# A change to a kernel

A Trainium2 kernel in raw Bass. Each change is traced through the code before it is run; then its result is given, and at the end why.

## The inputs

From the reference program:

~~~python
D_MODEL = 1024
BATCH = 1
SEQ = 1024
DEPTH = 1
N_META = 16
SSD_HEAD_DIM = 64
SSD_INNER = D_MODEL
SSD_HEADS = SSD_INNER // SSD_HEAD_DIM
SSD_GROUPS = 2
SSD_STATE = 128
SSD_CONV = 4
CHUNK = 128
SB_HEAD_DIM = 64
SB_WIDTH = D_MODEL
SB_HEADS = SB_WIDTH // SB_HEAD_DIM
Q_BLOCK = 128
MIX_WIDTH = SSD_INNER + SB_WIDTH
D_FF = 256 * ((8 * D_MODEL // 3 + 255) // 256)
FFN_CONV = 3
EPS = 1e-6
XBC_WIDTH = SSD_INNER + 2 * SSD_GROUPS * SSD_STATE
OFF_Z = 0
OFF_XBC = OFF_Z + SSD_INNER
OFF_DT = OFF_XBC + XBC_WIDTH
OFF_Q = OFF_DT + SSD_HEADS
OFF_K = OFF_Q + SB_WIDTH
OFF_V = OFF_K + SB_WIDTH
IN_COLS = OFF_V + SB_WIDTH
D_MIX = D_MODEL
NORM_EPS = 1e-6
GLA_HEADS = 4
GLA_DK = 64
GLA_DV = 128
GLA_KW = GLA_HEADS * GLA_DK
GLA_VW = GLA_HEADS * GLA_DV
GLA_GATE_RANK = 16
GLA_TAU = 16.0
GLA_CHUNK = 64
RWKV_HEAD = 64
RWKV_W = D_MIX - GLA_VW
RWKV_HEADS = RWKV_W // RWKV_HEAD
RWKV_DECAY_RANK = 64
RWKV_A_RANK = 64
RWKV_GN_EPS = 64e-5
GLA_IN = sum(GLA_SPLITS)
def setup_inputs(seed=0):
    out = dict(first_inputs(seed))
    for name, value in second_inputs(seed + 1).items():
        if name != "x":
            out[name + "_2"] = value
    return out
def setup_inputs(seed=0):
    import zlib
    import numpy as np
    out = dict(_drawn_inputs(seed))
    spreads = {}
    factors = {'ssd_conv_b': 5.757,
     'ffn_conv_b': 8.0,
     'gla_gate_bias_2': 5.15,
     'gla_norm_w_2': 4.399,
     'rwkv_w_up_2': 5.16,
     'rwkv_a0_2': 6.796,
     'rwkv_k_k_2': 15.944,
     'rwkv_k_a_2': 3.761,
     'rwkv_ln_w_2': 4.801,
     'rwkv_ln_b_2': 22.3}
    for name, (base, spread) in spreads.items():
        noise = np.random.default_rng([zlib.crc32(name.encode()), seed]).standard_normal(out[name].shape)
        drawn = base * np.exp(spread * noise) if base else spread * noise
        out[name] = __import__('jax').numpy.asarray(drawn.astype(out[name].dtype))
    for name, factor in factors.items():
        out[name] = (out[name] * factor).astype(out[name].dtype)
    return out
~~~

## The kernel

This version passes the check below. Parts that the changes do not touch are left out, as marked.

~~~python
from contextlib import ExitStack
import math
import concourse.bass as bass
from concourse import mybir
F32 = mybir.dt.float32
F16 = mybir.dt.float16
BF16 = mybir.dt.bfloat16
U32 = mybir.dt.uint32
ALU = mybir.AluOpType
ACT = mybir.ActivationFunctionType
P = 128
D = 1024
DB = D // P
SEQ, META = 1024, 16
T = META + SEQ
BANK = 512
# ... lines 17 to 29 left out
WSCALE = 64.0
SLOTS = 2
F0 = META - 2
FT = (T - F0) // NT
# ... lines 34 to 47 left out
class Phase(ExitStack):
# ... lines 49 to 53 left out
    def semaphore(self, name):
# ... lines 55 to 78 left out
def col(S, name, i=0, n=1):
    at, _ = _COLS[name]
    return S.cols[:, at + i:at + i + n]
def dcol(S, name, b, per=1, j=0):
# ... lines 83 to 86 left out
def linear_buffers(nc, ctx, w, first, kb, tag, side="left", parts=1, raw=None, like=None):
    L = Names()
    L.parts = parts
    L.w, L.first, L.kb, L.fetched, L.slots_cut = w, first, kb, False, 0
    if like is not None and raw is None:
        raw = like.raw
    L.raw = raw if raw is not None else ctx.enter_context(nc.sbuf_tensor(f"wraw_{tag}", [P, SLOTS, kb * P], F32, side=side))
    L.hi = like.hi if like is not None else ctx.enter_context(nc.sbuf_tensor(f"whi_{tag}", [P, SLOTS, kb * P], F16, side=side))
    L.lo = like.lo if like is not None else ctx.enter_context(nc.sbuf_tensor(f"wlo_{tag}", [P, SLOTS, kb * P], F16, side=side))
    L.landed = [ctx.semaphore(f"w_landed{s}_{tag}") for s in range(SLOTS)]
    L.cut = ctx.semaphore(f"w_cut_{tag}")
    L.step = ctx.semaphore(f"w_cut_step_{tag}")
    L.products = ctx.semaphore(f"products_{tag}")
    L.emptied = ctx.semaphore(f"psum_emptied_{tag}")
# ... lines 101 to 104 left out
    L.fetched = True
def stream_weights(sp, L, nb, then=None):
# ... lines 107 to 118 left out
def cut_first(nc, S, pool, L, slots=SLOTS):
    for s in range(L.slots_cut, slots):
        step = Chain(pool, L.step, 2 * s)
# ... lines 122 to 125 left out
    L.slots_cut = slots
# ... lines 127 to 129 left out
        step = Chain(pool, L.step, i * (2 * SLOTS) + 2 * s, alone=S)
# ... lines 131 to 140 left out
def products(nc, pe, L, xs, banks, first, nb, nt=NT, tb=TB, t0=0, after=None, ready=None, between=None):
# ... lines 142 to 186 left out
def fm(ap, nt=NT):
    return ap.rearrange("p (n t) -> p n t", n=nt)
def norm_cut(nc, ctx, tag, src, g, kb, width, hi, lo, side="right"):
    N = Names()
    N.src, N.g, N.kb, N.width, N.hi, N.lo = src, g, kb, width, hi, lo
    N.rs = ctx.enter_context(nc.sbuf_tensor(f"rs_{tag}", [P, width], F32, side=side))
    N.ysd, N.used, N.cut, N.cut_v = (ctx.semaphore(f"{n}_{tag}") for n in ("ys", "y_high", "y_cut", "y_cut_v"))
# ... lines 194 to 203 left out
        dve.wait_ge(N.cut_v, sum(by_vector(a) for a in range(b + 1)))
    elif b >= 0:
        dve.wait_ge(N.cut, sum(not by_vector(a) for a in range(b + 1)))
# ... lines 207 to 229 left out
def start_phase(nc, S, A, L, N, ahead):
    h = S.z[:, :, 0:TW]
    with Phase(nc) as ctx:
        raw = ctx.enter_context(nc.sbuf_tensor("xbc_raw", [P, SLOTS, CONV - 1 + TW], F32))
        acc = ctx.enter_context(nc.sbuf_tensor("xbc_acc", [P, SLOTS, TW], F32))
        sem = lambda n: ctx.semaphore(n)
# ... lines 236 to 244 left out
        (loaded, filled, preset, padded, zeroed, copied, conv, conv_step, silu, squared, added, summed, log, root, evicted) = (sem(n) for n in (
            "params_loaded", "masks_filled", "ones_set", "x_padded", "conv_zeroed", "raw_copied", "conv_done", "conv_step", "silu_done",
            "h_squared", "h_added", "h_summed", "h_log", "h_root", "first_evicted"))
        landed = [sem(f"h_landed{k}") for k in range(DB)]
# ... lines 249 to 478 left out
def ssd_phase(nc, S, L, Lq):
    QUADS, QH = 4, 4
    with Phase(nc) as ctx:
        sb = lambda n, shape: ctx.enter_context(nc.sbuf_tensor(n, shape, F32))
        sem = lambda n: ctx.semaphore(n)
# ... lines 484 to 507 left out
        with nc.Block() as block:
# ... lines 509 to 680 left out
            def _(act):
                def place(g):
                    b, n = g // NT, g % NT
                    act.wait_ge(s_lin, g + 1)
                    nc.scalar.activation(S.z[:, b, n * TB:(n + 1) * TB], lin_ps(g), ACT.Copy, scale=1.0 / WSCALE).then_inc(s_out, 1)
# ... lines 686 to 770 left out
            def _(dve):
# ... lines 772 to 835 left out
                for c in range(NCH):
# ... lines 837 to 847 left out
                    now = gated_by(c - 1)
# ... lines 849 to 878 left out
        self.keys = META + P * self.j
# ... lines 880 to 896 left out
def attention_phase(nc, S, L, Lo, N, qs, ks, v, zacc):
    with Phase(nc) as ctx:
        sem = lambda n: ctx.semaphore(f"att_{n}")
        sb = lambda n, shape, dt=F32: ctx.enter_context(nc.sbuf_tensor(f"att_{n}", shape, dt))
# ... lines 901 to 909 left out
        (s_lin, s_out, s_z, s_keep, s_one, s_scan, s_steps, s_turn, s_copied, s_pv, s_o, s_more, s_stashed) = (sem(n) for n in (
            "lin", "out", "z", "keep", "one", "scan", "v_steps", "turn", "copied", "pv", "o", "more", "stashed"))
# ... lines 912 to 923 left out
        flat = S.ps[:, :, :].rearrange("p a n -> p (a n)")
# ... lines 925 to 945 left out
        with nc.Block() as block:
# ... lines 947 to 1030 left out
            def _(pe):
# ... lines 1032 to 1049 left out
                def scores(n):
# ... lines 1051 to 1055 left out
                    keys = [[x[half(a), t.k0:T] for x in k16[t.p % 2]] for a in range(2)]
# ... lines 1057 to 1113 left out
            def _(act):
                def place(g):
                    b, n = g // NT, g % NT
                    p, kind = b // 3, b % 3
                    w = min(TB, T - n * TB)
                    act.wait_ge(s_lin, g + 1)
                    if kind == 0:
                        if p >= 2:
                            act.wait_ge(s_z, NSTEP * (p - 1))
                        out = (q16[p % 2][0] if p < PAIRS else qs[0])[:, n * TB:n * TB + w]
                    else:
                        if kind == 2 and p >= 1:
                            act.wait_ge(s_steps, p)
                        x = v if kind == 2 else k16[p % 2][0] if p < PAIRS else ks[0]
                        if p == PAIRS:
                            out = x[:, n * TB:n * TB + w]
                    if kind and p < PAIRS:
                        out = backward(x, n)
                    nc.scalar.activation(out, lin_ps(g)[:, 0:w], ACT.Copy, scale=1.0 / WSCALE).then_inc(s_out, 1)
# ... lines 1133 to 1234 left out
            def _(dve):
# ... lines 1236 to 1283 left out
                def scan(n, a):
# ... lines 1285 to 1327 left out
def linear_phase(nc, S, L, xs, nb, out, nt=NT, tb=TB, t0=0, plus=None, after=None, silu=None, norm=None, norm_from=0):
    banks = lambda s: S.ps[:, nt * s:nt * s + nt, :]
# ... lines 1330 to 1415 left out
def link(ctx, tag, w, src, add, hi, lo, post_g, pre_g, buf, r=0):
    C = Names()
    C.w, C.src, C.add, C.hi, C.lo, C.post_g, C.pre_g, C.r = w, src, add, hi, lo, post_g, pre_g, r
    C.buf = buf
    (C.summed, C.ln, C.root, C.made, C.added, C.sq, C.acc, C.x, C.high, C.low) = (
        ctx.semaphore(f"{n}_{tag}") for n in ("summed", "ln", "root", "made", "added", "sq", "acc", "x", "high", "low"))
    return C
def link_root(nc, S, act, C, i, kb):
    act.wait_ge(C.summed, 2 * C.r + i + 1)
    rs = C.buf.rs[i]
    nc.scalar.activation(rs, C.buf.sums(i), ACT.Ln, scale=1.0 / (kb * P), bias=S.eps[:, 0:1]).then_inc(C.ln, 1)
    act.wait_ge(C.ln, 2 * C.r + i + 1)
    nc.scalar.activation(rs, rs, ACT.Exp, scale=-0.5).then_inc(C.root, 1)
# ... lines 1429 to 1458 left out
def link_sum(nc, S, pe, C, i, of=None):
# ... lines 1460 to 1462 left out
def out_phase(nc, S, A, L, Lu, N, y1, early, hs, acc):
    x = S.xhi, S.xlo
    with Phase(nc) as ctx:
        sem = lambda n: ctx.semaphore("o_" + n)
        sb = lambda n, shape: ctx.enter_context(nc.sbuf_tensor("out_" + n, shape, F32))
        ys = sb("y", [P, 4, FW])
        sq, sq2, t, rs, acc2 = sb("sq", [P, NT, FT]), sb("sq2", [P, 2, FT]), sb("t", [P, 4, FT]), sb("rs", [P, 2, FT]), sb("acc2", [P, FT])
        N.y = [ys[:, j, :] for j in range(4)]
        sqz = hs[:, 0:NT, :].rearrange("p a n -> p (a n)")
        s_zsq, s_zacc, s_zsum, s_zln, s_zroot, s_whi, s_cut, s_pr, s_sq, s_acc, s_h = (sem(n) for n in (
# ... lines 1473 to 1487 left out
        buf.rs, buf.sq, buf.acc, buf.t = [rs[:, i, :] for i in range(2)], [sq2[:, i, :] for i in range(2)], acc2[:, :], [t[:, i, :] for i in range(4)]
        buf.sums = lambda i: S.ps[:, 6 + i, 0:FT]
        C = link(ctx, "mix", FT, None, None, None, None, "mix_post_g", "ffn_pre_g", buf)
# ... lines 1491 to 1654 left out
                    nc.vector.scalar_tensor_tensor(part_of("lo", i), raw_of(i), WSCALE, part_of("hi", i), ALU.mult, ALU.subtract).then_inc(s_cut, 1)
# ... lines 1656 to 1719 left out
    hi, lo = (x[:, s, j * P:(j + 1) * P] for x in (L.hi, L.lo))
    xhi, xlo = (x[:, j, F0 + n * FT:F0 + (n + 1) * FT] for x in (S.xhi, S.xlo))
    out = psum_tn(S, s)[:, n, 0:FT]
    nc.tensor.matmul(out, hi, xhi, start=(j == 0), stop=False)
    nc.tensor.matmul(out, hi, xlo, start=False, stop=False)
    return nc.tensor.matmul(out, lo, xhi, start=False, stop=(j == DB - 1))
PLAIN = 4
WINO = FFB - PLAIN
SPLITS = ("A11", "A12", "A22", "S1", "S2", "S3", "S4")
# ... lines 1729 to 1740 left out
def ffn_up_phase(nc, S, L, Ld, hs, ssq, rows, parked_z):
    last, last_x = slice(2 * FT, FW), slice(F0 + 2 * FT, T)
    with Phase(nc) as ctx:
        sb = lambda n, shape=(P, FW), dt=F32: ctx.enter_context(nc.sbuf_tensor(n, list(shape), dt))
        sem = lambda n: ctx.semaphore("ffn_" + n)
        raw, acc = sb("gate_raw"), sb("gate_conv")
# ... lines 1747 to 1754 left out
        s16 = [sb(f"s_{n}", (P, 4, BANK), F16) for n in ("hi", "lo")]
# ... lines 1756 to 1765 left out
        buf.rs, buf.sq, buf.acc = [third(raw, 0), third(raw, 1)], [third(acc, 0), third(acc, 1)], third(raw, 2)
# ... lines 1767 to 1769 left out
        C = link(ctx, "mix_last", FT, lambda k: S.z[:, k, last_x], lambda k: hs[:, k, :], lambda k: S.xhi[:, k, last_x], lambda k: S.xlo[:, k, last_x],
                 "mix_post_g", "ffn_pre_g", buf)
        s_zero, s_raw, s_step, s_conv, s_gelu, s_f, s_fhi, s_flo = (sem(n) for n in ("zero", "raw", "step", "conv", "gelu", "f", "hi", "lo"))
# ... lines 1773 to 1775 left out
        s_hi, s_lo = ({n: sem(f"{n}_{part}") for n in SPLITS} for part in ("hi", "lo"))
# ... lines 1777 to 1790 left out
        with nc.Block() as block:
# ... lines 1792 to 1828 left out
            def _(pool):
                def low_part(b):
                    s = b % SLOTS
                    pool.wait_ge(s_whigh, b - SLOTS + 1)
                    nc.gpsimd.tensor_tensor(L.lo[:, s, :], L.raw[:, s, :], L.hi[:, s, :], ALU.subtract).then_inc(L.cut, 1)
# ... lines 1834 to 2083 left out
            def _(dve):
# ... lines 2085 to 2090 left out
                def t_differences(r):
                    e, j = divmod(r, DB // 2)
                    now = temps_of(r)
# ... lines 2094 to 2204 left out
    buf.rs, buf.acc = [rows[0]] * 2, rows[1]
    buf.sq, buf.t = [rows[2], rows[3]], [rows[4], rows[5], rows[2], rows[3]]
# ... lines 2207 to 2213 left out
def ffn_down_phase(nc, S, A, Lz, Ld, L, down, ssq, parked_h, s_parked_h, parked_z):
    with Phase(nc) as ctx:
        sem = lambda n: ctx.semaphore("d_" + n)
        raw, whi, wlo = (ctx.enter_context(nc.sbuf_tensor(n + "_down", [P, SLOTS, SEQ], dt)) for n, dt in (("raw", F32), ("whi", F16), ("wlo", F16)))
        sq = ctx.enter_context(nc.sbuf_tensor("down_sq", [P, 2, BANK], F32))
        rows = [x[:, :, :].rearrange("p a n -> p (a n)").bitcast(F32) for x in (S.f_hi[1], S.f_lo[1])]
        row = lambda i: rows[i // 3][:, (i % 3) * BANK:(i % 3 + 1) * BANK]
        s_whi, s_cut, s_pr, s_sq, s_acc, s_zb = (sem(n) for n in ("whi", "cut", "products", "sq", "acc", "z_back"))
# ... lines 2222 to 2383 left out
        S.f_hi, S.f_lo = ((kept[i], rest[i], other[i]) for i in range(2))
# ... lines 2385 to 2389 left out
        S.xhi, S.xlo = x
# ... lines 2391 to 2394 left out
SUB = 64
NSUB = SEQ // SUB
NUNIT = SEQ // P
GLA_HEADS = 4
GLA_TAU = 16.0
GLA_DK_SCALE = 64 ** -0.5
GLR, GQ, GK, GV, GG, GLA_B = 0, 1, 3, 5, 9, 13
RWKV_P = 4
RWKV_H = 2 * RWKV_P
MIXED = 12
# ... lines 2405 to 2407 left out
R0, GLA0 = 1, 1 + 3 * RWKV_P
G0 = GLA0 + GLA_B
SECOND_B = G0 + RWKV_P
UNIT0 = GLA0 + GV + GLA_HEADS
# ... lines 2412 to 2414 left out
def second_masks(nc, S, pool, s_set):
    step = Chain(pool, s_set)
# ... lines 2417 to 2421 left out
        last = nc.gpsimd.memset(S.same[half, half], 1.0)
    step(last)
# ... lines 2424 to 2436 stand in the diff
        wa, d = W[:, 6, :], W[:, 7, :]
        kk, a_ = (lambda b: W[:, 8 + b % 2, :]), (lambda b: W[:, 10 + b % 2, :])
        sg, ep, en, em, t, rkr, sq, cum = (W[:, 12 + i, :] for i in range(8))
# ... lines 2440 to 2442 left out
        y = four(flat[:, SUB * SUB:2 * SUB * SUB])
# ... lines 2444 to 2452 left out
        gsq_flat = ssq[:, 0:GLA_HEADS * P]
        gsq = gsq_flat.rearrange("p (h n) -> p h n", n=P)
# ... lines 2455 to 2463 stand in the diff
        s_tp, s_tok, s_gs, s_gam, s_ds, s_st, s_o, s_oc, s_gsq, s_ss, s_ssc = (sem("g" + n) for n in (
            "tp", "tok", "scores", "am", "ds", "st", "o", "oc", "sq", "ss", "ssc"))
        banks = lambda i: S.ps[:, 2 * (i % 2):2 * (i % 2) + 2, :]
# ... lines 2467 to 2478 left out
        units_of = lambda j: (j - UNIT0, j - UNIT0 - 1, j - UNIT0 - 2)
        there = lambda c: 0 <= c < NUNIT
        def place(i):
            if i == 0:
                return wa
            if i < GLA0:
                return ub((i - R0) // 3, (i - R0) % 3)
            if i < G0:
                return W[:, i - GLA0, :]
            return hb(i - G0)
        K_, R_, V_ = range(3)
        with nc.Block() as block:
            @block.sync
            def _(sp):
# ... lines 2493 to 2511 left out
                for i in range(SLOTS, SECOND_B):
                    if i == 2 * SLOTS:
                        sp.wait_ge(C.added, DB)
# ... lines 2515 to 2522 left out
                    if i == 18:
                        sp.wait_ge(s_asb, RWKV_P * 4 * 16)
                        sp.wait_ge(s_parked[RWKV_P - 1], PARKS * 16)
                        sp.dma_start(flat[:, 0:SUB * SUB], D.a.rearrange("c r h n -> (c r h) n")).then_inc(s_at, 16)
                    if i == G0 + 1:
                        sp.wait_ge(s_inv, 1)
                        sp.dma_start(D.y.rearrange("c r h n -> (c r h) n"), flat[:, SUB * SUB:2 * SUB * SUB]).then_inc(s_y, 16)
# ... lines 2530 to 2533 left out
                sp.wait_ge(s_lin, SECOND_B)
                sp.dma_start(first_unit, D.units[0]).then_inc(s_first, 16)
# ... lines 2536 to 2551 stand in the diff
                    if b >= 1:
                        pool.wait_ge(s_parked[b - 1], PARKS * 16)
                    nc.gpsimd.tensor_tensor(kap, kk(b), em, ALU.mult).then_inc(s_pool, 1)
                    if b + 1 < RWKV_P:
                        nc.gpsimd.tensor_tensor(kk(b), kk(b), a_(b), ALU.mult).then_inc(s_pool, 1)
                        pool.wait_ge(s_pool, 2 * b + 2)
                        nc.gpsimd.tensor_tensor(bt, kk(b), en, ALU.mult).then_inc(s_fin, 1)
                    else:
                        pool.wait_ge(s_kn, b + 2)
# ... lines 2561 to 2575 stand in the diff
                    hi, lo = (x[:, i % SLOTS, j * P:(j + 1) * P] for x in (L.hi, L.lo))
                    xhi, xlo = (x[:, j, cols] for x in (S.xhi, S.xlo))
                    out = banks(i)[:, cols.start // BANK, cols.start % BANK:(cols.stop - 1) % BANK + 1]
# ... lines 2579 to 2581 left out
                def narrow(i):
                    pe.wait_ge(L.cut, i + 1)
                    pe.wait_ge(s_out, i - SLOTS + 1)
                    groups = P // GROUP
                    for n in range(2):
                        for j0 in range(0, DB, groups):
                            for w, x in ((L.hi, S.xhi), (L.hi, S.xlo), (L.lo, S.xhi)):
                                for a in range(groups):
                                    j = j0 + a
                                    last = nc.tensor.matmul(banks(i)[a * GROUP:(a + 1) * GROUP, n, :], w[:, i % SLOTS, j * P:j * P + GROUP],
                                                            x[:, j, n * BANK:(n + 1) * BANK], start=(j0 == 0 and w is L.hi and x is S.xhi),
# ... lines 2593 to 2598 stand in the diff
                    pe.wait_ge(L.cut, i + 1)
                    pe.wait_ge(s_out, i - SLOTS + 1)
# ... lines 2601 to 2605 left out
                    last.then_inc(s_lin, 1)
                def first_linears():
# ... lines 2608 to 2610 left out
                    for at, end in ((0, BANK), (BANK, SEQ - LAST), (SEQ - LAST, SEQ)):
                        for i in range(SLOTS):
# ... lines 2613 to 2616 left out
                            if end == SEQ:
                                last.then_inc(s_lin, 1)
                            if i == 0 and end == SEQ - LAST:
                                link_sum(nc, S, pe, C, 1)
                def low_ranks(b):
                    if b == 0:
                        pe.wait_ge(s_up, 16)
                        pe.wait_ge(s_tanh, 1)
# ... lines 2625 to 2627 left out
                    for n in range(2):
                        cols = slice(n * BANK, (n + 1) * BANK)
                        nc.tensor.matmul(xw[:, n, :], up[0:HD, b * P:(b + 1) * P], wa[0:HD, cols], start=True, stop=True)
# ... lines 2631 to 2636 stand in the diff
                def removal(b):
                    pe.wait_ge(s_fin, b + 1)
                    pe.wait_ge(s_pool, 2 * b + 1)
                    if b + 1 < RWKV_P:
                        pe.wait_ge(s_a, b + 2)
# ... lines 2642 to 2649 left out
                    last.then_inc(s_ab, 1)
                def unit_turns(c):
                    pe.wait_ge(s_gv, 9)
                    pe.wait_ge(s_out, GLA0 + GV + GLA_HEADS)
# ... lines 2654 to 2692 left out
                def amid(j):
                    c, before, _ = units_of(j)
# ... lines 2695 to 2702 left out
                def behind(j):
                    c, before, _ = units_of(j)
# ... lines 2705 to 2709 left out
                for i in range(SECOND_B + 1):
# ... lines 2711 to 2722 left out
                    elif kind == 1:
                        if b < RWKV_P:
                            pe.wait_ge(s_sq, b + 1)
                            pe.wait_ge(s_sg, b + 1)
                            by_head(sums, sq, s_sum)
                        if b >= 1:
                            removal(b - 1)
                    else:
# ... lines 2731 to 2733 left out
                        by_head(bsum, rkr, s_bon)
                    if i == GLA0 + 2:
                        pe.wait_ge(s_out, GLA0 + GLR + 1)
# ... lines 2737 to 2742 left out
                        last.then_inc(s_g, 1)
                    behind(i)
            @block.scalar
# ... lines 2746 to 2755 stand in the diff
                    if i == 0:
                        pass
                    elif i < GLA0:
                        b = (i - R0) // 3
                        if b >= 2:
                            act.wait_ge(s_parked[b - 2], PARKS * 16)
                    elif i == GLA0:
                        act.wait_ge(s_parked[2], PARKS * 16)
                    elif i == GLA0 + GK:
                        act.wait_ge(s_parked[3], PARKS * 16)
                        act.wait_ge(s_am, RWKV_P)
                    elif i >= GLA0 + GG:
# ... lines 2768 to 2774 stand in the diff
                        act.wait_ge(s_parked_h, 3 * 16)
                    act.wait_ge(s_x, b + 1)
                    if b >= 1:
                        act.wait_ge(s_em, b)
                    nc.scalar.activation(fm(sg, 2), xw, ACT.Sigmoid, bias=col(S, "rwkv_w0_2", b)).then_inc(s_sg, 1)
                    if b >= 2:
                        act.wait_ge(s_fin, b - 1)
                    nc.scalar.activation(fm(a_(b), 2), xa, ACT.Sigmoid, bias=col(S, "rwkv_a0_2", b)).then_inc(s_a, 1)
                    act.wait_ge(s_kk, b + 1)
                    if b >= 1:
                        act.wait_ge(s_kn, b)
                    nc.scalar.activation(sq, kk(b), ACT.Square).then_inc(s_sq, 1)
                def decays(b):
# ... lines 2788 to 2792 left out
                    nc.scalar.activation(ep, cum, ACT.Exp, scale=-DECAY).then_inc(s_ex, 1)
                    nc.scalar.activation(en, cum, ACT.Exp, scale=DECAY).then_inc(s_ex, 1)
                    act.wait_ge(s_em, b + 1)
                    nc.scalar.activation(em, em, ACT.Exp, scale=-DECAY).then_inc(s_ex, 1)
                    act.wait_ge(s_max, b + 1)
                    nc.scalar.activation(sq, sq, ACT.Ln).then_inc(s_ln, 1)
                    act.wait_ge(s_ln, b + 1)
# ... lines 2800 to 2816 left out
                for j in range(SECOND_B + 2):
# ... lines 2818 to 2824 left out
                    if 1 <= j <= SECOND_B:
                        empty(j - 1)
                    if j == 1:
                        act.wait_ge(s_mixed, 1)
                        nc.scalar.activation(wa[0:HD, :], wa[0:HD, :], ACT.Tanh).then_inc(s_tanh, 1)
# ... lines 2830 to 2834 left out
                    if j == GLA0 + 4:
                        act.wait_ge(s_gv, 2)
                        nc.scalar.activation(low, low, ACT.Exp).then_inc(s_exps, 1)
                        act.wait_ge(s_exps, 1)
                        nc.scalar.activation(low, low, ACT.Ln, bias=1.0).then_inc(s_ga, 1)
                    if j == GLA0 + 5:
# ... lines 2841 to 2843 left out
                    if j == GLA0 + 6:
                        act.wait_ge(s_gv, 7)
                        nc.scalar.activation(low, low, ACT.Exp).then_inc(s_ga, 1)
                    if there(c):
                        unit_sums_out(c)
# ... lines 2849 to 2864 stand in the diff
                    if b >= 1:
                        dve.wait_ge(s_asb, 64 * b)
                    nc.vector.tensor_tensor(asb, S.ps[:, 6:8, :].rearrange("p a (c n) -> p a c n", n=SUB),
                                            S.excl[:, :].unsqueeze(1).unsqueeze(1).to_broadcast([P, 2, NUNIT, SUB]), ALU.mult).then_inc(s_am, 1)
                def key_steps(b):
# ... lines 2870 to 2873 left out
                    nc.vector.tensor_scalar(kk(b), ub(b, K_), col(S, "rwkv_k_k_2", b), None, ALU.mult).then_inc(s_kk, 1)
                    dve.wait_ge(s_sg, b + 1)
                    if b >= 1:
                        dve.wait_ge(s_ex, 3 * b)
                        dve.wait_ge(s_fin, b)
                    nc.vector.tensor_tensor_scan(cum, S.scan[:, :], sg, 0.0, ALU.mult, ALU.add).then_inc(s_cum, 1)
                    dve.wait_ge(s_cum, b + 1)
                    nc.vector.tensor_tensor(em, cum, sg, ALU.subtract).then_inc(s_em, 1)
                def receptance_steps(b):
                    dve.wait_ge(s_sum, b + 1)
                    nc.vector.tensor_scalar(fm(sq, 2), sums, 1e-24, None, ALU.max).then_inc(s_max, 1)
                    if b >= 1:
                        removal_out(b - 1)
                    dve.wait_ge(s_a, b + 1)
                    step(nc.vector.tensor_scalar(t, a_(b), -1.0, col(S, "rwkv_k_a_2", b), ALU.add, ALU.mult))
                    step(nc.vector.scalar_tensor_tensor(t, t, 1.0, ub(b, K_), ALU.add, ALU.mult))
                    if b >= 1:
                        dve.wait_ge(s_bon, b)
                    nc.vector.scalar_tensor_tensor(rkr, ub(b, R_), col(S, "rwkv_r_k_2", b), t, ALU.mult, ALU.mult).then_inc(s_rkr, 1)
                def value_steps(b):
                    dve.wait_ge(s_ex, 3 * b + 3)
# ... lines 2895 to 2898 left out
                    dve.wait_ge(s_rs, b + 1)
                    nc.vector.tensor_tensor(kk(b), kk(b), sq, ALU.mult).then_inc(s_kn, 1)
                    dve.wait_ge(s_bon, b + 1)
                    if b >= 1:
                        dve.wait_ge(s_parked[b - 1], PARKS * 16)
                    nc.vector.tensor_tensor(fm(bonus, 2), bsum, fm(ub(b, V_), 2), ALU.mult).then_inc(s_bn, 1)
# ... lines 2905 to 2911 stand in the diff
                        if j == 2 + 3 * b:
                            key_steps(b)
# ... lines 2914 to 2919 left out
                def diag(base, j0, j1, i0, i1):
                    both = flat[:, base:base + 2 * STEP].rearrange("p (s r) -> p s r", s=2)[:, :, 0:HALF * SUB]
                    return both.rearrange("p s (j i) -> p s j i", i=SUB)[:, :, j0:j1, i0:i1]
                solve = Chain(dve, s_solve, 1)
                def substitute(n0, n1):
                    if n0 == 1:
                        dve.wait_ge(s_at, 16)
                        dve.wait_ge(s_solve, 1)
                        solve(nc.vector.tensor_scalar(diag(Y, 0, HALF, 0, HALF), diag(AT, 0, HALF, 0, HALF), -1.0, None, ALU.mult))
                        solve(nc.vector.memset(flat[:, SUB * SUB:2 * SUB * SUB][:, 0::SUB + 1], 1.0))
                    for n in range(n0, n1):
                        w = HALF - 1 - n
                        part = tmp[:, 0:2 * n * w].rearrange("p (s j i) -> p s j i", s=2, j=n)
                        solve(nc.vector.tensor_tensor(part, diag(Y, 0, n, n, n + 1).to_broadcast([P, 2, n, w]),
                                                      diag(AT, n, n + 1, n + 1, HALF).to_broadcast([P, 2, n, w]), ALU.mult))
                        rest = diag(Y, 0, n, n + 1, HALF)
                        ins = nc.vector.tensor_tensor(rest, rest, part, ALU.subtract)
                        if n < HALF - 2:
                            solve(ins)
                    if n1 == HALF - 1:
                        ins.then_inc(s_inv, 1)
# ... lines 2941 to 2958 stand in the diff
                gate(nc.vector.tensor_copy(dec[:, :, :], low[:, :, SUB - 1::SUB]))
                for c in range(2):
                    bc = gb[:, c, :].rearrange("p (n t) -> p n t", t=SUB)
# ... lines 2962 to 2968 stand in the diff
                gate(nc.vector.tensor_tensor(k, k, gx, ALU.mult))
# ... lines 2970 to 2980 left out
                def unit_state(c):
                    dve.wait_ge(s_ds, c + 1)
                    for n in range(2):
# ... lines 2984 to 2987 left out
                                                                  ds_ps[n][:, j * P:(j + 1) * P], ALU.mult, ALU.add)
# ... lines 2989 to 2994 stand in the diff
                    if there(c - 1):
                        unit_squares(c - 1)
                    if c in rest:
# ... lines 2998 to 3003 stand in the diff
        sb = lambda n, shape: ctx.enter_context(nc.sbuf_tensor("ru_" + n, shape, F32))
        sem = lambda n: ctx.semaphore("ru_" + n)
        part = lambda ap, at, n: ap[:, at:at + n]
        low_w, mid_w, high_w = (W[:, i:j, :].rearrange("p a n -> p (a n)") for i, j in ((0, 5), (13, 15), (19, 21)))
        flat = S.h_flat
        gate = flat[:, 0:RWKV_P * SEQ].rearrange("p (q n) -> p q n", q=RWKV_P)
# ... lines 3010 to 3012 left out
        x11 = S.scan[:, :].rearrange("p (s h n) -> p s h n", s=2, h=H)
        tkv = mid_w.rearrange("p (s j q a n) -> p s j q a n", s=2, j=2, q=RWKV_P, a=2)
        rb = part(flat, 4 * SEQ, 2 * SEQ).rearrange("p (s h n) -> p s h n", s=2, h=H)
        rk = part(flat, 6 * SEQ, SEQ).rearrange("p (h n) -> p h n", h=H)
        nw = part(flat, 7 * SEQ, SEQ).rearrange("p (h a n) -> p h a n", h=H, a=2)
# ... lines 3018 to 3025 left out
        sq, rs = (sb(n, [P, RWKV_P, P]) for n in ("y_sq", "y_rs"))
        o, og, ors = W[:, GV:GV + GLA_HEADS, :], W[:, GG:GG + GLA_HEADS, :], W[:, 15:19, :]
        mhi, mlo = merged
        s_center, s_sq, s_var, s_ln, s_rs, s_v, s_hi, s_lo, s_gl, s_grs, s_gv, s_ghi, s_glo, s_back, s_res = (sem("f" + n) for n in (
# ... lines 3030 to 3065 left out
        with nc.Block() as block:
# ... lines 3067 to 3134 left out
            def _(pe):
# ... lines 3136 to 3259 left out
                for c in range(-1, NUNIT):
                    now, ahead = c >= 0, c + 1 < NUNIT
# ... lines 3262 to 3314 left out
            def _(dve):
# ... lines 3316 to 3335 left out
                def keys(c):
                    dve.wait_ge(s_zt, c + 1)
                    dve.wait_ge(s_w, c)
                    nc.vector.tensor_copy(z[:, :, 0, :].rearrange("p (a q) n -> p a q n", a=2), by_half(bank(0))).then_inc(s_z0, 1)
                    dve.wait_ge(s_bt, c + 1)
                    nc.vector.tensor_copy(tokb[:, :, :, :].rearrange("p q a n -> p (q a n)"), bank(1)).then_inc(s_tokb, 1)
# ... lines 3342 to 3375 left out
                for c in range(-1, NUNIT):
                    now, ahead = c >= 0, c + 1 < NUNIT
# ... lines 3378 to 3426 left out
            def _(act):
# ... lines 3428 to 3442 left out
                for c in range(-1, NUNIT):
                    now, ahead = c >= 0, c + 1 < NUNIT
# ... lines 3445 to 3511 left out
def second_layer(nc, S, A, ctx, L, ssq, down, parked_h, s_parked_h, out):
# ... lines 3513 to 3517 left out
    sb = lambda e, n, shape, dt=F32, **kw: e.enter_context(nc.sbuf_tensor(n, shape, dt, **kw))
    W = Rows(sb(ctx, "second_work", [P, W_HIGH, SEQ]), down)
    S.same, S.incl2 = (sb(ctx, n, [P, P]) for n in ("same_chunk", "incl2"))
    S.incl, S.excl, S.eye2 = (sb(ctx, n, [P, SUB]) for n in ("incl", "excl", "eye2"))
    S.scan = sb(ctx, "scan_starts", [P, SEQ])
    plast = sb(ctx, "rwkv_last", [P, RWKV_P, NSUB])
    s_set, s_result = (ctx.semaphore(n) for n in ("masks_set", "result_out"))
# ... lines 3525 to 3532 left out
def persistent(nc, ctx, S):
    sb = lambda n, shape, dt=F32: ctx.enter_context(nc.sbuf_tensor(n, shape, dt))
    S.cols = sb("params", [P, NCOL])
    S.ones = sb("ones", [P, P])
    S.ident = sb("ident", [P, P])
    S.upper = sb("upper", [P, P])
    S.strict = sb("strict", [P, P])
    S.unseen = sb("unseen", [P, P])
    S.eps = sb("eps", [P, 1])
    S.gn_eps = sb("gn_eps", [P, 1])
    S.waited = ctx.enter_context(nc.semaphore("waited"))
    S.ps = ctx.enter_context(nc.psum_tensor("ps", [P, 8, BANK], F32))
def program(nc, A, out):
    with ExitStack() as ctx:
        S = Names()
        Phase.cleared.clear()
        persistent(nc, ctx, S)
        S.z = ctx.enter_context(nc.sbuf_tensor("z", [P, DB, TP], F32))
        x_scope = ExitStack()
        S.free_x = x_scope.close
        S.xhi, S.xlo = (x_scope.enter_context(nc.sbuf_tensor(n, [P, DB, TW], F16)) for n in ("x_hi", "x_lo"))
# ... lines 3554 to 3584 left out
        S.h = S.z[:, :, 0:TW]
        S.h_flat = S.z[:, :, :].rearrange("p a n -> p (a n)")
# ... lines 3587 to 3650 left out
~~~

## The check

Each version is built for the chip and then run in the instruction-level simulator with its race detector on. The run must end, and the outputs must be finite and agree with the reference within bounds. A version can fail by a data race, a semaphore race, a deadlock, NaN or inf, wrong values, a read of memory that it has not written, or a refusal by the build. The simulator fills memory that was never written with NaN and refuses most reads of bytes that still belong to an earlier tile.

## Change 1, to the kernel above

~~~diff
--- before.py
+++ after.py
@@ -2424,13 +2424,16 @@
     nc.gpsimd.tensor_tensor(S.incl2[:, :], S.same[:, :], S.upper[:, :], ALU.mult)
     nc.gpsimd.tensor_tensor(S.eye2[:, :], S.ident[:, 0:HD], S.ident[:, HD:P], ALU.add)
     step(nc.gpsimd.memset(S.scan[:, :], 1.0))
-    nc.gpsimd.memset(S.scan[:, :].rearrange("p (c t) -> p c t", t=SUB)[:, :, 0:1], 0.0)
+    nc.gpsimd.memset(S.scan[:, :].rearrange("p (c t) -> p c t", t=SUB)[:, :, 0:1], 0.0).then_inc(s_set, 1)
+MASKS_SET = 4
 def second_in_phase(nc, S, A, L, W, D, plast, ssq, parked_h, s_parked_h, s_set, first_unit, s_first):
     with Phase(nc) as ctx:
         sem = lambda n: ctx.semaphore("si_" + n)
         up = ctx.enter_context(nc.sbuf_tensor("decay_up", [P, RWKV_P * P], F32))
         gate_up = ctx.enter_context(nc.sbuf_tensor("gate_up", [P, 2 * P], F32))
         dec = ctx.enter_context(nc.sbuf_tensor("gla_dec", [P, 2, NSUB], F32))
+        mu_prev, mu_now = (ctx.enter_context(nc.sbuf_tensor(n, [P, GLA0], F32)) for n in ("mu_before", "mu_own"))
+        mu_at = lambda i: MIXED if i == 0 else (4, 0, 8)[(i - R0) % 3] + (i - R0) // 3
         flat = S.h_flat
         hb = lambda i: flat[:, i * SEQ:(i + 1) * SEQ]
         ub = lambda b, kind: W[:, 3 * (b % 2) + kind, :]
@@ -2455,9 +2458,9 @@
         buf = link_buffers(S, [W[:, 8 + i // 2, (i % 2) * BANK:(i % 2) * BANK + LAST] for i in range(6)], LAST)
         C = ffn_link(ctx, S, "ffn_last", W.high, "C", buf)
         gsum = W[:, 15:19, :]
-        (s_up, s_lin, s_out, s_w64, s_hi, s_x, s_sum, s_ab, s_bon, s_g, s_tanh, s_sg, s_a, s_sq, s_ex, s_ln, s_rs, s_exps, s_step, s_mixed, s_kk,
+        (s_up, s_lin, s_out, s_hi, s_x, s_sum, s_ab, s_bon, s_g, s_tanh, s_sg, s_a, s_sq, s_ex, s_ln, s_rs, s_exps, s_step, s_mixed, s_kk,
          s_cum, s_em, s_max, s_am, s_rkr, s_rv, s_kn, s_bn, s_fin, s_pool, s_asb, s_at, s_solve, s_inv, s_cols, s_y, s_gv, s_ga) = (sem(n) for n in (
-            "up", "lin", "out", "w64", "hi", "x", "sum", "ab", "bon", "g", "tanh", "sg", "a", "sq", "ex", "ln", "rs", "exps", "step", "mixed", "kk",
+            "up", "lin", "out", "hi", "x", "sum", "ab", "bon", "g", "tanh", "sg", "a", "sq", "ex", "ln", "rs", "exps", "step", "mixed", "kk",
             "cum", "em", "max", "am", "rkr", "rv", "kn", "bn", "fin", "pool", "asb", "at", "solve", "inv", "cols", "y", "gv", "ga"))
         s_clear, s_gate = sem("clear"), sem("gate_up")
         s_parked = [sem(f"parked{b}") for b in range(RWKV_P)]
@@ -2536,16 +2539,6 @@
                 sp.wait_ge(s_y, 32)
             @block.gpsimd
             def _(pool):
-                def scaled(i):
-                    if i < SECOND_B:
-                        pool.wait_ge(L.landed[i % SLOTS], 16 * (i // SLOTS + 1))
-                        raw = L.raw[:, i % SLOTS, :]
-                        nc.gpsimd.tensor_scalar(raw, raw, WSCALE, 1.0, ALU.mult, ALU.mult).then_inc(s_w64, 1)
-                def low_part(i):
-                    if i < SECOND_B:
-                        pool.wait_ge(s_hi, i - 1)
-                        w = i % SLOTS
-                        nc.gpsimd.tensor_tensor(L.lo[:, w, :], L.raw[:, w, :], L.hi[:, w, :], ALU.subtract).then_inc(L.cut, 1)
                 def keys(b):
                     pool.wait_ge(s_kn, b + 1)
                     pool.wait_ge(s_ex, 3 * b + 3)
@@ -2561,15 +2554,10 @@
                         nc.gpsimd.tensor_tensor(bt, bt, en, ALU.mult).then_inc(s_fin, 1)
                 nc.gpsimd.memset(gate_up[:, :], 0.0).then_inc(s_clear, 1)
                 second_masks(nc, S, pool, s_set)
-                for j in range(SECOND_B):
-                    if j:
-                        low_part(j + 1)
-                    scaled(j + 2)
-                    for b in range(RWKV_P):
-                        if j == 4 + 3 * b:
-                            keys(b)
-                    if j == 2:
-                        nc.gpsimd.memset(flat[:, SUB * SUB:2 * SUB * SUB], 0.0).then_inc(s_solve, 1)
+                pool.wait_ge(C.added, DB)
+                nc.gpsimd.memset(flat[:, SUB * SUB:2 * SUB * SUB], 0.0).then_inc(s_solve, 1)
+                for b in range(RWKV_P):
+                    keys(b)
             @block.tensor
             def _(pe):
                 def product(i, cols, j):
@@ -2593,6 +2581,7 @@
                                                             stop=(j0 > 0 and w is L.lo), skip_group_check=True)
                     last.then_inc(s_lin, 1)
                 def linear(i, between):
+                    pe.wait_ge(s_mixed, min(i - SLOTS + 1, GLA0))
                     if i == GLA0:
                         narrow(i)
                         return
@@ -2631,6 +2620,7 @@
                         last = nc.tensor.matmul(xa[:, n, :], up[HD:P, b * P:(b + 1) * P], wa[HD:P, cols], start=True, stop=True)
                     last.then_inc(s_x, 1)
                 def by_head(out, x, done_):
+                    pe.wait_ge(s_set, MASKS_SET)
                     for n in range(2):
                         last = nc.tensor.matmul(out[:, n, :], S.same[:, :], x[:, n * BANK:(n + 1) * BANK], start=True, stop=True)
                     last.then_inc(done_, 1)
@@ -2746,10 +2736,10 @@
             def _(act):
                 def high(i):
                     if i < SECOND_B:
-                        act.wait_ge(s_w64, i - 1)
+                        act.wait_ge(L.landed[i % SLOTS], 16 * (i // SLOTS + 1))
                         if i >= SLOTS:
                             act.wait_ge(s_lin, i - SLOTS + 1)
-                        nc.scalar.activation(L.hi[:, i % SLOTS, :], L.raw[:, i % SLOTS, :], ACT.Copy).then_inc(s_hi, 1)
+                        nc.scalar.activation(L.hi[:, i % SLOTS, :], L.raw[:, i % SLOTS, :], ACT.Copy, scale=WSCALE).then_inc(s_hi, 1)
                 def empty(i):
                     act.wait_ge(s_lin, i + 1)
                     func = ACT.Copy
@@ -2768,7 +2758,10 @@
                         func = ACT.Silu
                         if i >= G0:
                             act.wait_ge(s_inv, 1)
-                    nc.scalar.activation(fm(place(i), 2), banks(i), func, scale=1.0 / WSCALE).then_inc(s_out, 1)
+                    if i < GLA0:
+                        nc.scalar.activation(fm(place(i), 2), banks(i), ACT.Identity, scale=mu_now[:, mu_at(i):mu_at(i) + 1]).then_inc(s_out, 1)
+                    else:
+                        nc.scalar.activation(fm(place(i), 2), banks(i), func, scale=1.0 / WSCALE).then_inc(s_out, 1)
                 def gates(b):
                     nc.scalar.preload_act_table(ACT.Sigmoid)
                     if b == 0:
@@ -2849,16 +2842,21 @@
             @block.vector
             def _(dve):
                 step = Chain(dve, s_step)
+                nc.vector.tensor_scalar(mu_prev[:, :], col(S, "rwkv_mu_2", 0, GLA0), 1.0 / WSCALE, None, ALU.mult)
+                nc.vector.tensor_scalar(mu_now[:, :], col(S, "rwkv_mu_2", 0, GLA0), -1.0 / WSCALE, 1.0 / WSCALE, ALU.mult, ALU.add)
                 for n in range(DB + 2):
                     link_post(nc, S, dve, C, n)
                 for n in range(DB + 1):
                     link_pre(nc, S, dve, C, n)
+                def low_part(i):
+                    dve.wait_ge(s_hi, i - SLOTS + 1)
+                    w = i % SLOTS
+                    nc.vector.scalar_tensor_tensor(L.lo[:, w, :], L.raw[:, w, :], WSCALE, L.hi[:, w, :], ALU.mult, ALU.subtract).then_inc(L.cut, 1)
                 def mix(i):
-                    ub_, mu = place(i), col(S, "rwkv_mu_2", MIXED if i == 0 else (4, 0, 8)[(i - R0) % 3] + (i - R0) // 3)
+                    now = place(i)[:, 1:SEQ]
+                    before = banks(i).rearrange("p a n -> p (a n)")[:, 0:SEQ - 1]
                     dve.wait_ge(s_out, i + 1)
-                    nc.vector.tensor_scalar(d[:, 0:1], ub_[:, 0:1], -1.0, None, ALU.mult)
-                    step(nc.vector.tensor_tensor(d[:, 1:SEQ], ub_[:, 0:SEQ - 1], ub_[:, 1:SEQ], ALU.subtract))
-                    nc.vector.scalar_tensor_tensor(ub_, d, mu, ub_, ALU.mult, ALU.add).then_inc(s_mixed, 1)
+                    nc.vector.scalar_tensor_tensor(now, before, mu_prev[:, mu_at(i):mu_at(i) + 1], now, ALU.mult, ALU.add).then_inc(s_mixed, 1)
                     dve.wait_ge(s_mixed, i + 1)
                 def removal_out(b):
                     dve.wait_ge(s_ab, b + 1)
@@ -2905,7 +2903,9 @@
                     if b + 1 == RWKV_P:
                         dve.wait_ge(s_kn, b + 1)
                         nc.vector.tensor_tensor(bt, kk(b), a_(b), ALU.mult).then_inc(s_kn, 1)
+                dve.wait_ge(s_set, MASKS_SET)
                 for j in range(1, GLA0 + 3):
+                    low_part(j + 1)
                     if j - 1 < GLA0:
                         mix(j - 1)
                     for b in range(RWKV_P):
@@ -2941,18 +2941,22 @@
                         dve.wait_ge(s_inv, 1)
                         nc.vector.tensor_copy(x11, y[:, 0:HALF, 0:HALF].rearrange("p m k -> p k m")).then_inc(s_cols, 1)
                 gate = Chain(dve, s_gv)
+                low_part(GLA0 + 4)
                 dve.wait_ge(s_g, 1)
                 for c in range(2):
                     last = nc.vector.tensor_scalar(fm(gx[:, c, :], 2), gate_ps(c), col(S, "gla_gate_bias_2", c), None, ALU.add)
                 gate(last)
                 gate(nc.vector.scalar_tensor_tensor(low, gx, -1.0, gx, ALU.mult, ALU.min))
+                low_part(GLA0 + 5)
                 dve.wait_ge(s_ga, 1)
                 gate(nc.vector.scalar_tensor_tensor(gx, gx, 0.0, low, ALU.min, ALU.subtract))
                 gate(nc.vector.tensor_scalar(gx, gx, 1.0 / GLA_TAU, None, ALU.mult))
                 for c in range(2):
                     last = nc.vector.tensor_tensor_scan(gb[:, c, :], S.scan[:, :], gx[:, c, :], 0.0, ALU.mult, ALU.add)
                 gate(last)
+                low_part(GLA0 + 6)
                 substitute(1, 6)
+                low_part(GLA0 + 7)
                 dve.wait_ge(s_ga, 3)
                 dve.wait_ge(s_out, GLA0 + GV)
                 nc.vector.scalar_tensor_tensor(q, q, GLA_DK_SCALE, low, ALU.mult, ALU.mult)
@@ -2962,7 +2966,10 @@
                     last = nc.vector.tensor_tensor(low[:, c, :].rearrange("p (n t) -> p n t", t=SUB),
                                                    bc[:, :, SUB - 1:SUB].to_broadcast([P, NSUB, SUB]), bc, ALU.subtract)
                 gate(last)
-                substitute(6, 15)
+                substitute(6, 10)
+                low_part(GLA0 + 8)
+                substitute(10, 15)
+                low_part(GLA0 + 9)
                 dve.wait_ge(s_ga, 4)
                 nc.vector.memset(gst, 0.0)
                 gate(nc.vector.tensor_tensor(kst, k, low, ALU.mult))
@@ -2989,6 +2996,7 @@
                         last.then_inc(s_st, 1)
                 rest = {0: (19, 22), 1: (22, 26), 2: (26, HALF - 1)}
                 substitute(15, 19)
+                low_part(UNIT0 + 1)
                 for c in range(NUNIT + 1):
                     if there(c):
                         unit_front(c)
@@ -2998,6 +3006,8 @@
                         substitute(*rest[c])
                     if there(c):
                         unit_state(c)
+                    if UNIT0 + 2 + c < SECOND_B:
+                        low_part(UNIT0 + 2 + c)
 def rwkv_units_phase(nc, S, D, W, plast, L, spare, ssq, merged, parked_h, back, out, s_result, first_unit, s_first):
     H = RWKV_H
     with Phase(nc) as ctx:
~~~

### Trace

1. Hunks in order.
   - `second_masks`: its last memset gains `.then_inc(s_set, 1)`. `MASKS_SET = 4`.
   - New SBUF tensors `mu_prev`, `mu_now`, [P, 13]. `s_w64` is removed.
   - Pool: `scaled` and `low_part` are removed. The `s_solve` memset now follows `pool.wait_ge(C.added, DB)`, and `keys(b)` runs in a bare loop.
   - PE: `linear` waits on `s_mixed`; `by_head` waits on `s_set`.
   - ACT: `high` waits on `L.landed` and scales by 64. `empty` for i < 13 uses Identity with a [P,1] scale.
   - DVE: fills the two mu tensors, takes over `low_part`, and `mix` reads PSUM. `low_part` calls are spread through the block.

2. Constants: GLA0 = 1 + 12 = 13, G0 = 26, SECOND_B = 30, UNIT0 = 13 + 5 + 4 = 22, SLOTS = 2.

3. Is every weight block cut once and in order? The DVE loop j = 1..15 calls `low_part(j + 1)`, giving 2..16. The later calls give 17, 18, 19, 20, 21, 22, then `UNIT0 + 1` = 23. In the c loop, `24 + c < 30` gives 24..29 for c = 0..5. Blocks 2..29 appear once, ascending. Blocks 0 and 1 were outside the old pool loop too, whose first cut was also block 2.

4. Slot reuse. `low_part(i)` waits `s_hi >= i - 1`, the old count. `high(i)` waited `s_lin >= i - 1`, so product i-2 has finished with `hi` and `lo` of that slot. For i = 2 it waits for `landed[0] >= 32`; for i = 29, `landed[1] >= 16*15`. The DVE reads `L.raw` behind `s_hi`, hence behind the landing. ACT's next write of that `hi` slot waits for `s_lin >= i + 1`, and PE's product i needs `L.cut >= i + 1`, so the DVE read is over. Arithmetic: hi = fp16(64w), lo = 64w - hi, as before.

5. The mixing values. `mu_now` = (1 - mu)/64 and `mu_prev` = mu/64. ACT writes acc(t)(1 - mu)/64; the DVE adds acc(t-1) mu/64 for t = 1..1023. Column 0 keeps u(1 - mu), equal to the old u + mu(-u). `mu_at` spans 0..12, inside 13 columns. The only PSUM tensor input is `before`; `now` is SBUF and in place at identical addresses, so this is legal.

6. Who orders ACT's read of `mu_now`? It is written before the DVE's link steps, and ACT reads after `s_lin >= 1`. The first products consume the cut x that those link steps produce. The exact link lines are left out, but `link_post` and `link_pre` follow the mu writes on the in-order DVE. `col` was already a per-partition operand. The Trainium skill's page on ScalarE says identity is in every table set, so no table problem arises.

7. Could PE overwrite PSUM that `mix` still reads? The pairs are banks 0-1 and 2-3. At i = 2 PE waits `s_mixed >= 1`, so mix(0) is done; at i = 13, 12, so mix(11) is done; at i = 14, 13, so mix(12) is done. Later values stay at 13. For i = 13 the wait stands before `narrow`. The DVE itself follows ACT's read through `s_out >= i + 1`. The bank collision described in the PSUM page is therefore excluded.

8. Does that new wait deadlock? At DVE j, `low_part(j + 1)` needs linear(j - 1), which needs mix(j - 3): done. mix(j - 1) then needs linear(j - 1) and ACT's evacuation. PE linear(j + 1) needs cut(j + 1) and mix(j - 1), both at DVE j. Steps at j = 2 + 3b, such as `key_steps`, wait on PE work that can proceed through linear(3 + 3b). The ACT and PE loop heads are partly left out.

9. SP holds. At i = 18 it waits for `s_asb` and `s_parked[3]`. `removal_out(3)` comes right after the j loop, whose deepest cut is block 16, loaded before 18. Parks that need `keys(b)` formerly followed `scaled(6 + 3b)`, so loads through 6 + 3b preceded them; the DVE at j = 4 + 3b needs only 5 + 3b. At i = 27 SP waits for `s_inv`, signalled at c = 2 by `substitute(26, 31)`. Until then the DVE has needed at most block 25, and block 27 is cut at c = 3. No circle.

10. Gate section. Could `low_part(20)` wait on ACT stuck at `s_gv >= 7`? That ACT wait is at j = 19, late in the iteration, and linear(19) needs only block 19. A `high` call could stand only in the omitted lines before it. The following `low_part(21)` comes after the gate that makes 7. ACT's j = 17 wait for `s_gv` 2 is met before `low_part(18)`. No cycle appears on the printed lines.

11. Masks. Lost ordering through the pool's `L.cut` is replaced by the `s_set` waits in `by_head` and before the DVE loop, before `S.scan` and `S.excl` are read. Is 4 right? Printed increments are `step(last)`, `step(memset scan)` and the new one: 3. Lines 2417-2421 are left out; `S.same` must be cleared before the half-blocks are set to 1.0 on the pool, so one earlier step fits, making 4. This remains the least visible count.

12. The y memset. Formerly it followed `scaled(4)`, whose load SP issued after `C.added >= 8`; now the same condition is direct. It no longer follows the first products. Would `link_pre` still read these bytes? `W.high` is the link operand, and `gates` waits for `s_parked_h` before writing `W[:, 12, :]`, which suggests the summed h lies in W rows. The old order did not wait on `s_parked_h` either. The exact link body is left out, so some risk remains.

13. Pool `keys(b)` keeps its waits on `s_kn`, `s_ex` and `s_parked`. The small tensors add 104 bytes of data per partition, so the space sum is skipped.

14. Forecast. No printed line gives a certain fault. The riskiest new access is the DVE's PSUM read in `mix`, closed by `pe.wait_ge(s_mixed, min(i - SLOTS + 1, GLA0))`. The mask count and the earlier memset carry the residual risk; a pass is expected.

Verdict before the run: it passes the check (chance of passing: 82 in 100).

### Result

The version passed the check. It also gave the right result on a Trainium2 chip.

## Why change 1 passed

A near version failed with a data race:

~~~text
RaceCondition: Single-core race (core 0)
READ(scan_starts) without proper synchronization with prior op WRITE(scan_starts) which is Pool instruction #299, but this READ is only synchronized with Pool instructions through #289.
Prior Instruction I-21809 :  PL Memset out=[dt.float32@scan_starts_set:[[1024, 128], [1, 1024]]] mode=Const constant=1065353216  update:S[masks_set]++1
[cut]
~~~

From that version to this one:

~~~diff
--- before.py
+++ after.py
@@ -2425,5 +2425,6 @@
     nc.gpsimd.tensor_tensor(S.eye2[:, :], S.ident[:, 0:HD], S.ident[:, HD:P], ALU.add)
     step(nc.gpsimd.memset(S.scan[:, :], 1.0))
-    nc.gpsimd.memset(S.scan[:, :].rearrange("p (c t) -> p c t", t=SUB)[:, :, 0:1], 0.0)
+    nc.gpsimd.memset(S.scan[:, :].rearrange("p (c t) -> p c t", t=SUB)[:, :, 0:1], 0.0).then_inc(s_set, 1)
+MASKS_SET = 4
 def second_in_phase(nc, S, A, L, W, D, plast, ssq, parked_h, s_parked_h, s_set, first_unit, s_first):
     with Phase(nc) as ctx:
@@ -2620,4 +2621,5 @@
                     last.then_inc(s_x, 1)
                 def by_head(out, x, done_):
+                    pe.wait_ge(s_set, MASKS_SET)
                     for n in range(2):
                         last = nc.tensor.matmul(out[:, n, :], S.same[:, :], x[:, n * BANK:(n + 1) * BANK], start=True, stop=True)
@@ -2902,4 +2904,5 @@
                         dve.wait_ge(s_kn, b + 1)
                         nc.vector.tensor_tensor(bt, kk(b), a_(b), ALU.mult).then_inc(s_kn, 1)
+                dve.wait_ge(s_set, MASKS_SET)
                 for j in range(1, GLA0 + 3):
                     low_part(j + 1)
~~~

`S.scan`, `S.same` and `S.excl` are filled on Pool by `second_masks`. Before the change Pool also ran `low_part`, after the masks. Its `L.cut` increments let PE multiply, and the `s_w64` increments of `scaled`, also after the masks, let ACT cut; later waits on PE and ACT could carry the mask order to DVE as well. Which wait carried it to the first read depends partly on left-out lines. The change gives `low_part` to DVE and removes `s_w64`, so neither is raised by Pool now.

The break was most likely at the first DVE read of the masks. `dve.wait_ge(s_set, MASKS_SET)` before the `j` loop keeps it right, together with the new `.then_inc(s_set, 1)` on the last memset and `pe.wait_ge(s_set, MASKS_SET)` in `by_head`.

The near version lacks exactly these lines. Its message names READ(scan_starts) against Pool #299, synchronised only through #289, and shows the prior op as the memset of 1.0 (constant 1065353216). The reader is not named; it is likely the `tensor_tensor_scan` in `key_steps`. Whether the PE read of `S.same` would have raced alone is not run.

The rule comes from the message and the code: a read on another engine needs a wait that covers the write. The Trainium skill's overview says likewise that engines synchronise only through semaphores.

The trace in hindsight. Step 11 decided it: it saw that the order carried by Pool's `L.cut` was lost and found the `s_set` waits that replace it, though it did not name `s_w64`, the other Pool semaphore that the change removes. 

Step 11 inferred the fourth increment from left-out lines; three are printed. The pass supports 4. Step 9 rests on left-out lines for `removal_out(3)` and takes `HALF - 1` as 31, though `HALF` is not printed. Steps 8 and 10 rest on partly omitted loop heads, steps 6 and 12 on unprinted link bodies. The pass settles, for this schedule, the doubts over deadlock and over the `s_solve` memset after `C.added`. Step 4 did not test what lets SP reload `L.raw`; those lines are left out.

To carry over. When a kernel moves work off an engine that also fills constants, check which readers of those constants were ordered only through the moved work's semaphore. Then count the increments, the last write's included, behind the wait that replaces it.
